# A change to a kernel

A Trainium2 kernel in raw Bass for eight cores. Each change is traced through the code before it is run; then its result is given, and at the end why.

## The inputs

From the reference program:

~~~python
D_MODEL = 1024
BATCH = 1
SEQ = 16384
DEPTH = 1
HEAD_DIM = 64
ATTN_GROUPS = ((128, 1), (512, 4), (2048, 16))
HEADS_PER_GROUP = 4
N_ATTN_HEADS = HEADS_PER_GROUP * len(ATTN_GROUPS)
ATTN_WIDTH = N_ATTN_HEADS * HEAD_DIM
ATTN_OUT_WIDTH = HEADS_PER_GROUP * HEAD_DIM
POOL_WINDOWS = (2, 4, 8, 16)
POOL_GROUP_WIDTH = D_MODEL // 16
POOL_WIDTH = POOL_GROUP_WIDTH * len(POOL_WINDOWS)
N_BRANCHES = 2
IN_WIDTH = 3 * ATTN_WIDTH + POOL_WIDTH + N_BRANCHES * D_MODEL
FFN_HIDDEN = -(-8 * D_MODEL // (3 * 256)) * 256
ROPE_THETA = 10000.0
EPS = 1e-6
NEG_INF = -1e30
kernel_name = "hybrid_dilated_attn_pool_gated_swiglu"
def setup_inputs(seed: int = 0) -> dict:
    key = jax.random.key(seed)
    ks = jax.random.split(key, 13)
    f32 = jnp.float32
    def w(k, shape, fan_in):
        return jax.random.normal(k, shape, f32) * (fan_in ** -0.5)
    def gain(k, n):
        return 1.0 + 0.1 * jax.random.normal(k, (DEPTH, n), f32)
    return {
        "x": jax.random.normal(ks[0], (BATCH, SEQ, D_MODEL), f32),
        "g_pre_mix": gain(ks[1], D_MODEL),
        "w_in": w(ks[2], (DEPTH, D_MODEL, IN_WIDTH), D_MODEL),
        "w_pool_mix": w(ks[3], (DEPTH, len(POOL_WINDOWS), POOL_GROUP_WIDTH, POOL_GROUP_WIDTH), POOL_GROUP_WIDTH),
        "pool_scale": gain(ks[4], POOL_WIDTH),
        "w_proj_attn": w(ks[5], (DEPTH, ATTN_OUT_WIDTH, D_MODEL), ATTN_OUT_WIDTH),
        "w_proj_pool": w(ks[6], (DEPTH, POOL_WIDTH, D_MODEL), POOL_WIDTH),
        "w_out": w(ks[7], (DEPTH, D_MODEL, D_MODEL), D_MODEL),
        "g_post_mix": gain(ks[8], D_MODEL),
        "g_pre_ffn": gain(ks[9], D_MODEL),
        "w_gate_up": w(ks[10], (DEPTH, D_MODEL, 2 * FFN_HIDDEN), D_MODEL),
        "w_down": w(ks[11], (DEPTH, FFN_HIDDEN, D_MODEL), FFN_HIDDEN),
        "g_post_ffn": gain(ks[12], D_MODEL),
    }
~~~

## The kernel

This version passes the check below. Parts that the changes do not touch are left out, as marked.

~~~python
import numpy as np
import concourse.bass as bass
import concourse.mybir as mybir
from concourse.bass_utils import run_bass_kernel_spmd
F32 = mybir.dt.float32
BF16 = mybir.dt.bfloat16
AF = mybir.ActivationFunctionType
ALU = mybir.AluOpType
NCORES = 8
S = 16384
D = 1024
T = S // NCORES
NT = T // 128
HT = 2048
FF = 2816
NJ = FF // 128
EPS = 1e-6
KB = 1024
DEBUG_TAPS = False
class Ev:
    __slots__ = ("sem", "val")
    def __init__(self, sem, val):
        self.sem = sem
        self.val = val
class Eng:
    def __init__(self, name):
        self.name = name
        self.ops = []
        self.meta = []
        self.sem = None
        self.count = 0
        self.seen = {}
    def wait(self, *evs):
        for ev in evs:
            if ev is None:
                continue
            if isinstance(ev, (list, tuple)):
                self.wait(*ev)
                continue
            key = id(ev.sem)
            if self.seen.get(key, 0) >= ev.val:
                continue
            self.seen[key] = ev.val
            sem, val = ev.sem, ev.val
            self.meta.append(("wait", id(sem), val))
            self.ops.append(lambda e, sem=sem, val=val: e.wait_ge(sem, val))
    def op(self, fn, waits=(), signal=True):
        self.wait(*waits)
        if signal:
            self.count += 1
            sem, val = self.sem, self.count
            self.meta.append(("inc", id(sem), 1))
            self.ops.append(lambda e, fn=fn, sem=sem: fn(e).then_inc(sem, 1))
            return Ev(sem, val)
        self.ops.append(lambda e, fn=fn: fn(e))
        return None
    def last(self):
        return Ev(self.sem, self.count) if self.count else None
    def dma(self, out, in_, dsem, waits=(), **kw):
        self.wait(*waits)
        dsem.count += 16
        sem = dsem.sem
        self.meta.append(("inc", id(sem), 16))
        self.ops.append(lambda e, out=out, in_=in_, sem=sem, kw=kw: e.dma_start(out=out, in_=in_, **kw).then_inc(sem, 16))
        return Ev(sem, dsem.count)
class DSem:
    def __init__(self, sem):
        self.sem = sem
        self.count = 0
class Prog:
# ... lines 71 to 76 left out
        self.sp = Eng("sync")
# ... lines 78 to 83 left out
    def new_sem(self, name):
        cm = self.nc.semaphore(name)
        h = cm.__enter__()
        self._ctx.append(cm)
        return h
    def dsem(self, name):
        return DSem(self.new_sem(name))
    def sb(self, name, shape, dtype, off):
        esz = 2 if dtype == BF16 else 4
        n = 1
        for s_ in shape[1:]:
            n *= s_
        assert off % 32 == 0, (name, off)
        assert off + n * esz <= ARENA_BYTES, (name, off, n * esz)
        self.nsb += 1
        return self.nc.alloc_sbuf_tensor_at("%s_%d" % (name, self.nsb), list(shape), dtype, offset=ARENA_BASE + off)
    def barrier(self):
        evs = [e.last() for e in self.cengs]
        for e in self.engs:
            e.wait(*evs)
# ... lines 104 to 130 left out
            def _(e):
                for f in self.pe.ops:
                    f(e)
            @block.scalar
            def _(e):
                for f in self.act.ops:
                    f(e)
            @block.vector
            def _(e):
                for f in self.dve.ops:
                    f(e)
            @block.gpsimd
            def _(e):
                for f in self.pool.ops:
                    f(e)
            @block.sync
            def _(e):
                for f in self.sp.ops:
                    f(e)
        for cm in reversed(self._ctx):
            cm.__exit__(None, None, None)
ARENA_BASE = 18432
ARENA_BYTES = 229376 - ARENA_BASE
class Ring:
    def __init__(self, items):
        self.items = list(items)
        self.free = [None] * len(self.items)
        self.i = 0
    def get(self):
        k = self.i % len(self.items)
        self.i += 1
        return k, self.items[k], self.free[k]
    def release(self, k, ev):
        self.free[k] = ev
def build_program(taps=(), stop_after=None):
    nc = bass.Bass("TRN2", target_bir_lowering=False)
    def din(name, shape, dt=F32):
        return nc.dram_tensor(name, list(shape), dt, kind="ExternalInput").ap()
# ... lines 169 to 184 left out
    cos_d = din("cost", [128, HT + T + 512])
    sin_d = din("sint", [128, HT + T + 512])
# ... lines 187 to 189 left out
    out_d = nc.dram_tensor("out", [T, D], F32, kind="ExternalOutput").ap()
    x1s_d = nc.dram_tensor("x1s", [T, D], F32, kind="Internal").ap()
    tap_d = {}
    for name, shape, dt in taps:
        tap_d[name] = nc.dram_tensor("tap_" + name, list(shape), dt, kind="ExternalOutput").ap()
    P = Prog(nc)
    pe, act, dve, pool, sp = P.pe, P.act, P.dve, P.pool, P.sp
    d_tap = P.dsem("d_tap")
    def tap(name, ap):
        if name not in tap_d:
            return
        P.barrier()
        nd = len(tap_d[name].shape)
        idx = tuple(slice(None) for _ in range(nd))
        evt = sp.dma(tap_d[name][idx], ap, d_tap)
        for e_ in P.engs:
            e_.wait(evt)
    def finish():
        P.barrier()
        P.run()
        pscm.__exit__(None, None, None)
        return nc
    pscm = nc.psum_tensor("ps", [128, 8, 512], F32)
    ps = pscm.__enter__()
    bank_free = [None] * 8
    o = 0
    def take(nbytes):
        nonlocal o
        r = o
        o += (nbytes + 63) // 64 * 64
        return r
# ... lines 221 to 236 left out
    R_HT = take(32 * KB)
    R_K = take(35328)
    R_Q = take(24 * KB)
    R_V = take(36480)
    R_W = take(24 * KB)
    R_WS = take(8 * KB)
    R_ST = take(17 * KB)
    R_ZT = take(8 * KB)
    R_YP = take(8 * KB)
    R_PT = take(4 * KB)
    R_END = o
    assert o + 4 * KB <= ARENA_BYTES, o
    hT = P.sb("hT", [128, 8, 2048], BF16, R_HT)
# ... lines 250 to 252 left out
    KOFF = [1920, 1536, 0]
    qT = P.sb("qT", [128, 6, 2048], BF16, R_Q)
    R_X = R_V + 8 * KB
    v_part = [(0, 16, P.sb("vA0", [128, 16, 4, 64], BF16, R_V)), (16, 48, P.sb("vA1", [128, 32, 4, 64], BF16, R_X)),
              (48, 69, P.sb("vA2", [128, 21, 4, 64], BF16, R_X + 16512))]
    def v_blk(blk):
        for lo, hi, t in v_part:
            if lo <= blk < hi:
                return t[:, blk - lo, :, :]
# ... lines 262 to 265 left out
    ev_ms4 = dve.op(lambda e: e.memset(wmixb[:, :, :], 0.0))
    pool.wait(ev_ms1)
    dve.wait(ev_const)
    wqk = P.sb("wqk", [128, 12, 8, 128], BF16, R_W)
    wvr = P.sb("wvr", [128, 3, 8, 256], BF16, R_YP)
    wu_t = [P.sb("wu%d" % i, [128, 8, 128], BF16, R_WS + i * 2 * KB) for i in range(2)]
    wld_ev = {}
    wld_sem = {}
    def wload(group, out, in_, waits=()):
        if group not in wld_sem:
            wld_sem[group] = P.dsem("d_w_" + group)
        wld_ev[group] = pool.dma(out, in_, wld_sem[group], waits=list(waits))
    def load_wk(g):
        for c in (6 + 2 * g, 7 + 2 * g):
            wload("wk%d" % g, wqk[:, c, :, :], wk_d[c - 6])
    def load_wv(g):
        wload("wv%d" % g, wvr[:, 2 - g, :, :], wv_d[g])
    def load_wq(g):
        for c in (2 * g, 2 * g + 1):
            wload("wq%d" % g, wqk[:, c, :, :], wq_d[c])
    wload("ident", ident[:, :], ident_d[:, :])
    pe.wait(wld_ev["ident"])
    ss_col = [0]
    rstd_mode = {"act": False}
    def rstd_chain(ev_ss, col):
        if rstd_mode["act"]:
            e1 = act.op(lambda e: e.activation(out=msA[:, col:col + 1], in_=ssA[:, col:col + 1], func=AF.Sqrt, scale=1.0 / D, bias=EPS), waits=[ev_ss])
            return dve.op(lambda e: e.reciprocal(out=rsA[:, col:col + 1], in_=msA[:, col:col + 1]), waits=[e1])
        e1 = pool.op(lambda e: e.tensor_scalar(out=msA[:, col:col + 1], in0=ssA[:, col:col + 1], scalar1=1.0 / D, scalar2=EPS,
                                               op0=ALU.mult, op1=ALU.add), waits=[ev_ss])
        e2 = pool.op(lambda e: e.tensor_tensor(out=rsA[:, col:col + 1], in0=msA[:, col:col + 1], in1=nhalf[:, :], op=ALU.pow), waits=[e1])
        return e2
    NXB = 10
    xst = [P.sb("xst%d" % i, [128, D], F32, (R_ST + i * 4 * KB) if i < 2 else (R_ZT + (i - 2) * 4 * KB)) for i in range(4)]
    xst += [P.sb("xst%d" % (4 + i), [128, D], F32, R_HT + i * 4 * KB) for i in range(NXB - 4)]
    xsb = [P.sb("xsb%d" % i, [128, D], BF16, R_ST + 8 * KB + i * 2 * KB) for i in range(2)]
# ... lines 302 to 304 left out
    def sq_accum(in_ap, col, waits, jl=None, st=None):
        jl = junks if jl is None else jl
        st = junk_st if st is None else st
        k = st["i"] % 2
        st["i"] += 1
        ev = act.op(lambda e: e.activation(out=jl[k][:, :], in_=in_ap, func=AF.Square, accum_out=ssA[:, col:col + 1]),
                    waits=list(waits) + [st["ev"][k]])
        st["ev"][k] = ev
        return ev
    d_x = [P.dsem("d_x%d" % i) for i in range(NXB + 4)]
    xst_free = [None] * (NXB + 4)
    xsb_free = [None, None, None]
    tr_ring = Ring([0, 1])
# ... lines 318 to 322 left out
    NTH = HT // 128
    hTf = P.sb("hTf", [128, 8, 1024], F32, R_HT)
    xld, xcol, xss, xrs, xsc, hev = {}, {}, {}, {}, {}, {}
    def x_buf(i):
        n = i - NTH
        if n < 0:
            return i % NXB, xst[i % NXB][:, :].rearrange("p (a b) -> p a b", a=2)
        if 4 <= n < 8:
            return NXB + n - 4, hTf[:, 2 * (n - 4):2 * (n - 4) + 2, 512:1024]
        return n % 4, xst[n % 4][:, :].rearrange("p (a b) -> p a b", a=2)
    def x_load(i):
        xb, buf = x_buf(i)
        src = xh[i * 128:(i + 1) * 128, :] if i < NTH else xo[(i - NTH) * 128:(i - NTH + 1) * 128, :]
        xld[i] = sp.dma(buf, src.rearrange("p (a b) -> p a b", a=2), d_x[xb], waits=[xst_free[xb]])
    def t_sq(i):
        col = xcol[i] = ss_col[0] % 48
        ss_col[0] += 1
        jk = junk_st["i"] % 2
        junk_st["i"] += 1
        ev = act.op(lambda e: e.activation(out=junks[jk][:, :].rearrange("p (a b) -> p a b", a=2), in_=x_buf(i)[1], func=AF.Square,
                                           accum_out=ssA[:, col:col + 1]), waits=[xld[i], junk_st["ev"][jk]])
        junk_st["ev"][jk] = ev
        if i < NTH:
            xrs[i] = rstd_chain(ev, col)
        else:
            xss[i] = act.op(lambda e: e.activation(out=msA[:, col:col + 1], in_=ssA[:, col:col + 1], func=AF.Sqrt, scale=1.0 / D, bias=EPS), waits=[ev])
    def t_rc(i):
        col = xcol[i]
        xrs[i] = dve.op(lambda e: e.reciprocal(out=rsA[:, col:col + 1], in_=msA[:, col:col + 1]), waits=[xss[i]])
    def t_xs(i, on_act):
        xb, buf = x_buf(i)
        b3, col = i % 3, xcol[i]
        dst = xsb[b3][:, :].rearrange("p (a b) -> p a b", a=2)
        if on_act:
            ev = act.op(lambda e: e.activation(out=dst, in_=buf, func=AF.Copy, scale=rsA[:, col:col + 1]), waits=[xrs[i], xsb_free[b3]])
        else:
            ev = dve.op(lambda e: e.tensor_scalar(out=dst, in0=buf, scalar1=rsA[:, col:col + 1], scalar2=None, op0=ALU.mult),
                        waits=[xrs[i], xsb_free[b3]])
        xst_free[xb] = ev
        xsc[i] = ev
    def t_tr(i):
        b3 = i % 3
        k_, bank, fr = tr_ring.get()
        psb = ps[:, bank, :].bitcast(BF16).rearrange("p (k t) -> p k t", k=8)
        pe.wait(xsc[i], fr)
        for k in range(8):
            ev_tr = pe.op(lambda e, k=k: e.transpose(out=psb[:, k, :], in_=xsb[b3][:, k * 128:(k + 1) * 128], identity=ident[:, :]),
                          signal=(k == 7))
        xsb_free[b3] = ev_tr
        dst, c0 = (hTs, i % 8 * 128) if i < NTH else (hT, (i - NTH) * 128)
        if i >= NTH:
            ew = [xsc[t] for t in (range(6, NTH) if i < NTH + 8 else range(NTH + 4, NTH + 8))]
        else:
            ew = [str_pe.get(i - 8), str_pe.get(("k", i // 4 - 2)), ev_hc.get(i - 8)]
        ev_ev = dve.op(lambda e: e.tensor_tensor(out=dst[:, :, c0:c0 + 128], in0=psb,
                                                 in1=gpre[:, :].unsqueeze(2).to_broadcast([128, 8, 128]), op=ALU.mult), waits=[ev_tr] + ew)
        tr_ring.release(k_, ev_ev)
        bank_free[bank] = ev_ev
        hev[i] = ev_ev
    def t_hc(i):
        c0, c1 = i % 8 * 128, 128 * (i % 4) + 32 * (i // 4)
        ev_hc[i] = act.op(lambda e: e.activation(out=hTc[:, :, c1:c1 + 32], in_=hTs[:, :, c0 + 96:c0 + 128], func=AF.Copy), waits=[hev[i]])
    pj_ring = Ring([2, 3, 4, 5, 6, 7])
    def proj_fm(wfn, rhsfn, n, extra_waits=()):
        k_, bank, fr = pj_ring.get()
        pe.wait(fr, bank_free[bank], *extra_waits)
        ev = None
        for k in range(8):
            ev = pe.op(lambda e, k=k: e.matmul(ps[:, bank, 0:n], lhsT=wfn(k), rhs=rhsfn(k), start=(k == 0), stop=(k == 7)),
                       signal=(k == 7))
        return k_, bank, ev
    RS = R_V + 8 * KB
    cs = [[P.sb("cos%d" % i, [128, 512], F32, off), P.sb("sin%d" % i, [128, 512], F32, off + 2 * KB)] for i, off in enumerate((RS, RS + 4 * KB, R_V, R_V + 4 * KB))]
    qb_t = [P.sb("qb%d" % i, [128, 512], BF16, RS + 8 * KB + i * KB) for i in range(2)]
    t1_t = [P.sb("t1_%d" % i, [128, 512], F32, RS + 10 * KB + i * 2 * KB) for i in range(2)]
    assert RS + 16 * KB <= R_X + 16512
    t2_t = [P.sb("t2b_%d" % i, [128, 512], F32, R_WS + 4 * KB + i * 2 * KB) for i in range(2)]
    d_cs = [P.dsem("d_cs%d" % i) for i in range(4)]
    cs_free = [None] * 4
    cs_left = [0] * 4
    def load_tables(b, col0, nuse):
        assert cs_left[b] == 0
        cs_left[b] = nuse
        sp.dma(cs[b][0][:, :], cos_d[:, col0:col0 + 512], d_cs[b], waits=[cs_free[b]])
        return b, sp.dma(cs[b][1][:, :], sin_d[:, col0:col0 + 512], d_cs[b])
    DIL = (1, 4, 16)
    def q_dst(c, b):
        g = c // 2
        if g == 0:
            return qT[:, c, b * 512:(b + 1) * 512]
        n = 512 // DIL[g]
        return qT[:, c, :].rearrange("p (r L) -> p r L", r=DIL[g])[:, :, b * n:(b + 1) * n]
    def k_dst(g, pr, e0, n):
        if g == 0:
            return kT[0][:, pr, e0 - KOFF[0]:e0 - KOFF[0] + n]
        j0 = (e0 - KOFF[g]) // DIL[g]
        return kT[g][:, pr, :].rearrange("p (r L) -> p r L", r=DIL[g])[:, :, j0:j0 + n // DIL[g]]
    rope_state = {"pending": None, "u": 0, "qb_free": [None, None], "t1_free": [None, None], "t2_free": [None, None]}
    def rope_flush():
        pd = rope_state["pending"]
        rope_state["pending"] = None
        if pd is None:
            return
        (ub, n, g, bankA, kA, evA, ev_qb, csb, t0, ev_cs, dst) = pd
        kB, bankB, frB = pj_ring.get()
        ev_rot = pe.op(lambda e: e.matmul(ps[:, bankB, 0:n], lhsT=rotm[:, :], rhs=qb_t[ub][:, 0:n], start=True, stop=True),
                       waits=[ev_qb, frB, bank_free[bankB], wld_ev["rotm"]])
        rope_state["qb_free"][ub] = ev_rot
        def form(t):
            return t.rearrange("p (r j) -> p r j", r=16) if g == -3 else t
        def tab_ap(j):
            return cs[csb][j][:, :].rearrange("p (r j) -> p r j", r=16)[:, :, 24:32] if g == -3 else cs[csb][j][:, t0:t0 + n]
        ev_t1 = dve.op(lambda e: e.tensor_tensor(out=form(t1_t[ub][:, 0:n]), in0=form(ps[:, bankA, 0:n]), in1=tab_ap(0), op=ALU.mult),
                       waits=[evA, ev_qb, ev_cs, rope_state["t1_free"][ub]])
        ev_t2 = dve.op(lambda e: e.tensor_tensor(out=form(t2_t[ub][:, 0:n]), in0=form(ps[:, bankB, 0:n]), in1=tab_ap(1), op=ALU.mult),
                       waits=[ev_rot, rope_state["t2_free"][ub]])
        pj_ring.release(kA, ev_t1)
        bank_free[bankA] = ev_t1
        pj_ring.release(kB, ev_t2)
        bank_free[bankB] = ev_t2
        cs_free[csb] = ev_t2
        cs_left[csb] -= 1
        i0, i1 = t1_t[ub][:, 0:n], t2_t[ub][:, 0:n]
        if g == -1:
            i0, i1 = (t.rearrange("p (r j) -> p r j", r=4) for t in (i0, i1))
        elif g == -2:
            i0, i1 = (t.rearrange("p (s j) -> p s j", s=4) for t in (i0, i1))
        elif g:
            i0, i1 = (t.rearrange("p (j r) -> p r j", r=DIL[g]) for t in (i0, i1))
        ev_o = pool.op(lambda e: e.tensor_tensor(out=dst, in0=i0, in1=i1, op=ALU.add), waits=[ev_t1, ev_t2])
        rope_state["t1_free"][ub] = ev_o
        rope_state["t2_free"][ub] = ev_o
        rope_state["out"] = ev_o
    def rope_unit(chunk, src, n, g, tab, dst, waits, t0=0):
        u = rope_state["u"]
        rope_state["u"] += 1
        ub = u % 2
        k_, bank, ev = proj_fm(lambda k: wqk[:, chunk, k, :], lambda k: src[:, k, :], n, waits)
        ev_qb = act.op(lambda e: e.activation(out=qb_t[ub][:, 0:n], in_=ps[:, bank, 0:n], func=AF.Copy),
                       waits=[ev, rope_state["qb_free"][ub]])
        rope_flush()
        rope_state["pending"] = (ub, n, g, bank, k_, ev, ev_qb, tab[0], t0, tab[1], dst)
    def v_block(wv_tile, g, tok_ap_fn, blk, extra_waits=(), evac="act"):
        k_, bank, fr = pj_ring.get()
        pe.wait(fr, bank_free[bank], *extra_waits)
        ev = None
        for k in range(8):
            ev = pe.op(lambda e, k=k: e.matmul(ps[:, bank, 0:256], lhsT=tok_ap_fn(k), rhs=wv_tile[:, 2 - g, k, :], start=(k == 0), stop=(k == 7)),
                       signal=(k == 7))
        src = ps[:, bank, 0:256].rearrange("p (h d) -> p h d", h=4)
        if evac == "act":
            ev2 = act.op(lambda e: e.activation(out=v_blk(blk), in_=src, func=AF.Copy), waits=[ev])
        else:
            ev2 = dve.op(lambda e: e.tensor_copy(out=v_blk(blk), in_=src), waits=[ev])
        pj_ring.release(k_, ev2)
        bank_free[bank] = ev2
        return ev2
    def blk_idx(g, s_, m):
        if g == 0:
            return 48 if m == 0 else 31 + m
        if g == 1:
            return 49 + s_ if m == 0 else 16 + 4 * s_ + (m - 1)
        return 53 + s_ if m == 0 else s_
    def k_stream(q, pr):
        c0 = q % 2 * 512
        dst = kT[2][:, pr, :].rearrange("p (r L) -> p r L", r=16)[:, 4 * q:4 * q + 4, 0:128]
        rope_unit(10 + pr, hTs[:, :, c0:c0 + 512], 512, -1, tab_h[q], dst, [wld_ev["wk2"], [hev[t] for t in range(4 * q, 4 * q + 4)]])
        str_pe[("k", q)] = pe.last()
    def v_stream(r):
        c0 = r % 8 * 128
        v_block(wvr, 2, lambda k: hTs[:, k, c0:c0 + 128], blk_idx(2, r, 0), extra_waits=[wld_ev["wv2"], hev[r]], evac="act" if r % 4 == 0 else "dve")
        str_pe[r] = pe.last()
    def k_halo(g, pr):
        if g:
            dst = kT[1][:, pr, :].rearrange("p (s L) -> p s L", s=4)[:, :, 0:128]
            rope_unit(8 + pr, hTc, 512, -2, tab_n, dst, [wld_ev["wk1"], ev_hc[NTH - 1]])
        else:
            rope_unit(6 + pr, hTd, 128, -3, tab_n, kT[0][:, pr, 0:128], [wld_ev["wk0"], ev_hd])
    def v_halo(g, r, evac):
        fn = (lambda k: hTc[:, k, 128 * r:128 * r + 128]) if g else (lambda k: hTd[:, k, :])
        v_block(wvr, g, fn, blk_idx(g, r, 0), extra_waits=[wld_ev["wv%d" % g], ev_hc[NTH - 1], ev_hd], evac=evac)
    own = NTH
    own_k = [0, 0]
    def own_tick(batch):
# ... lines 507 to 510 left out
        if lo <= k - 1 < hi:
            t_rc(own + k - 1)
        if lo <= k - 3 < hi:
            t_tr(own + k - 3)
        if lo <= k - 2 < hi:
            n = k - 2
            t_xs(own + n, n % 2 == 0 or n > 3)
            if 8 <= n < 12:
                x_load(own + n + 4)
        if batch and k < 8:
            x_load(own + k + 4)
        if k < hi:
            t_sq(own + k)
    warm = act.op(lambda e: e.activation(out=msA[:, 0:1], in_=nhalf[:, :], func=AF.Square), waits=[ev_ms1])
    for i in range(6):
# ... lines 526 to 533 left out
    for s_ in range(NTH + 8):
        i = s_ - 2
        if 0 <= i < NTH:
# ... lines 537 to 541 left out
            if i == 11:
                tab_own = load_tables(3, HT, 12)
            if i == 13:
                tab_n = load_tables(2, HT + T, 4)
        if 0 <= s_ - 3 < NTH:
            t_tr(s_ - 3)
# ... lines 548 to 553 left out
        if s_ >= 9 and s_ % 4 == 1 and s_ <= 21:
            rope_flush()
            if s_ <= 13:
                tab_h.append(load_tables((s_ - 9) // 4, 1024 + 128 * (s_ - 9), 2))
        if 18 <= s_ < 22:
            if s_ == 18:
                xst_free[NXB:] = [[xsc[t] for t in range(6, NTH)]] * 4
            x_load(NTH + s_ - 14)
        if s_ < NTH:
# ... lines 563 to 567 left out
    ev_hd = act.op(lambda e: e.activation(out=hTd[:, :, :].rearrange("p k (r j) -> p k r j", j=8), in_=hTc[:, :, :].rearrange("p k (r j) -> p k r j", j=32)[:, :, :, 24:32],
                                          func=AF.Copy), waits=[ev_hc[NTH - 1]])
    ev_hu = act.op(lambda e: e.activation(out=hTu[:, :, :].rearrange("p k (q s) -> p k s q", s=4), in_=hTc[:, :, 31:512:32].rearrange("p k (s q) -> p k s q", s=4),
                                          func=AF.Copy), waits=[ev_hc[NTH - 1]])
    def u_halo(c):
        k_, bank, ev = proj_fm(lambda k: wu_t[c][:, k, :], lambda k: hTu[:, k, :], 16, [wld_ev["wu"], ev_hu])
        ev2 = dve.op(lambda e: e.tensor_copy(out=uh[:, c, :], in_=ps[:, bank, 0:16]), waits=[ev])
        pj_ring.release(k_, ev2)
        bank_free[bank] = ev2
    L = 2064
    LH = 1040
    Xc = [P.sb("X0", [128, L], F32, R_ST + 8256), P.sb("X1", [128, L], F32, R_ST)]
    Yc = [P.sb("Y0", [128, LH], F32, R_X + 8 * KB), P.sb("Y1", [128, LH], F32, R_ST + 8256)]
    Zc = [P.sb("Z0", [128, LH], F32, R_X + 8 * KB + 4160), P.sb("Z1", [128, LH], F32, R_ST + 8256 + 4160)]
    assert R_ST + 8256 + 8320 <= R_ZT and R_X + 8 * KB + 8320 <= R_X + 16512
    zT = P.sb("zT", [128, 2, 2048], BF16, R_ZT)
    ypool = zT
    ev_X = [[], []]
    def u_unit(c, b):
        k_, bank, ev = proj_fm(lambda k: wu_t[c][:, k, :], lambda k: hT[:, k, b * 512:(b + 1) * 512], 512)
        ev2 = act.op(lambda e: e.activation(out=Xc[c][:, 16 + b * 512:16 + (b + 1) * 512], in_=ps[:, bank, 0:512], func=AF.Copy),
                     waits=[ev])
        pj_ring.release(k_, ev2)
        bank_free[bank] = ev2
        ev_X[c].append(ev2)
    rope_ev = {}
    tick_at = {0: (1, 5, 7, 9), 1: (0, 2, 4, 6, 8, 9, 10)}
    for b in range(4):
        tab = tab_own
        order = (10, 11, 8, 9, 6, 7, 4, 5, 2, 3, 0, 1) if b < 3 else (10, 4, 11, 5, 8, 2, 9, 3, 6, 0, 7, 1)
        for n, c in enumerate(order):
            g = c // 2 % 3
            dst = q_dst(c, b) if c < 6 else k_dst(g, c % 2, HT + b * 512, 512)
            rope_unit(c, hT[:, :, b * 512:(b + 1) * 512], 512, g, tab, dst,
                      [wld_ev["w%s%d" % ("q" if c < 6 else "k", g)], [hev[own + 4 * b + t] for t in range(4)]])
            rope_ev[order[n - 1]] = rope_state["out"]
            if n == 0 and b < 3:
                tab_own = load_tables(b % 2, HT + (b + 1) * 512, 12)
            if n in tick_at.get(b, ()):
                own_tick(1)
            if b == 0 and n == 3:
                for pr in range(2):
                    k_halo(1, pr)
                    own_tick(1)
                for r in range(4):
                    v_halo(1, r, "dve")
                    if r == 1:
                        rope_flush()
                    if r % 2:
                        own_tick(1)
            if b == 0 and n == 5:
                for pr in range(2):
                    k_halo(0, pr)
                v_halo(0, 0, "dve")
                for c2 in range(2):
                    wload("wu", wu_t[c2][:, :, :], wu_d[c2])
            if b == 1 and n == 5:
                for c2 in range(2):
                    u_halo(c2)
                wload("masks", masks[:, :, :], masks_d[:, :, :])
                for g in range(4):
                    c, hf = g // 2, g % 2
                    wload("wmix", wmixb[64 * hf:64 * hf + 64, c, 64 * hf:64 * hf + 64], wmix_d[g, :, :], waits=[ev_ms4])
            if b == 1 and n == 11:
                act.wait(pe.last())
                dve.wait(pe.last(), act.last())
                for c2 in range(2):
                    ev_X[c2].append(dve.op(lambda e, c2=c2: e.tensor_copy(out=Xc[c2][:, 0:16], in_=uh[:, c2, :])))
            if b > 1 and n % 3 == 2:
                u_unit(b - 2, n // 3)
    assert own_k == [7, 15]
    rope_flush()
    rope_ev[order[-1]] = rope_state["out"]
    ev_qk = pe.last()
    ev_rope = [ev_qk, dve.last(), pool.last(), ev_const]
    def window_half(eng, c, hh):
        Y, Z, X, t0 = Yc[c], Zc[c], Xc[c], 1024 * hh
        n = 4 if c else 2
        st = {}
        def y1():
            st[0] = eng.op(lambda e: e.tensor_tensor(out=Y[:, 1:LH], in0=X[:, t0 + 1:t0 + LH], in1=X[:, t0:t0 + LH - 1], op=ALU.add),
                           waits=ev_X[c] + [ev_z0 if c else None, ev_wz[c]])
        def z1():
            p0 = 0 if c else 64
            st[1] = eng.op(lambda e: e.tensor_tensor(out=Z[p0:128, 3:LH], in0=Y[p0:128, 3:LH], in1=Y[p0:128, 1:LH - 2], op=ALU.add), waits=[st[0]])
        def y2():
            st[2] = eng.op(lambda e: e.tensor_tensor(out=Y[:, 7:LH], in0=Z[:, 7:LH], in1=Z[:, 3:LH - 4], op=ALU.add), waits=[st[1]])
        def z2():
            st[3] = eng.op(lambda e: e.tensor_tensor(out=Z[64:128, 15:LH], in0=Y[64:128, 15:LH], in1=Y[64:128, 7:LH - 8], op=ALU.add), waits=[st[2]])
        def mean(p0):
            S = Z if p0 else Y
            p1 = p0 + 64
            ev = dve.op(lambda e: e.scalar_tensor_tensor(out=zT[p0:p1, c, t0:t0 + 1024], in0=S[p0:p1, 16:LH], scalar=invw[p0:p1, c:c + 1],
                                                         in1=X[p0:p1, t0 + 16:t0 + LH], op0=ALU.mult, op1=ALU.subtract), waits=[st[n - 1]])
            if hh == 0:
                ev = dve.op(lambda e: e.tensor_tensor(out=S[p0:p1, 16:32], in0=S[p0:p1, 16:32], in1=invc[p0:p1, c, :], op=ALU.mult), waits=[ev])
                ev = dve.op(lambda e: e.tensor_tensor(out=zT[p0:p1, c, 0:16], in0=S[p0:p1, 16:32], in1=X[p0:p1, 16:32], op=ALU.subtract), waits=[ev])
            ev_wz[c] = ev
        return [y1, z1, y2, z2][:n], [lambda: mean(0), lambda: mean(64)]
    ev_z0 = []
    ev_wz = [None, None]
    def v_own(g, s_, m, evac="act"):
        if g == 0:
            cols = slice((m - 1) * 128, m * 128)
        elif g == 1:
            cols = slice(512 * (m - 1) + s_, 512 * m, 4)
        else:
            cols = slice(s_, 2048, 16)
        v_block(wvr, g, lambda k: hT[:, k, cols], blk_idx(g, s_, m), evac=evac)
    def pool_mix(c, b):
        k_, bank, fr = pj_ring.get()
        ev = pe.op(lambda e: e.matmul(ps[:, bank, 0:512], lhsT=wmixb[:, c, :], rhs=zT[:, c, b * 512:(b + 1) * 512], start=True, stop=True),
                   waits=[fr, bank_free[bank], wld_ev["wmix"], ev_wz[c]])
        ev2 = act.op(lambda e: e.activation(out=ypool[:, c, b * 512:(b + 1) * 512], in_=ps[:, bank, 0:512], func=AF.Copy,
                                            scale=pscale[:, c:c + 1]), waits=[ev])
        pj_ring.release(k_, ev2)
        bank_free[bank] = ev2
    acc = P.sb("acc", [128, 2, 2, 2048], F32, R_W)
    PT = [P.sb("PT%d" % i, [128, 2, 512], BF16, off) for i, off in enumerate((R_END, R_END + 2 * KB, R_X + 6 * KB, R_YP))]
    pt_free = [None] * 4
    def pt_slot(u):
        return u % 3 if u < 18 or u % 3 < 2 else 3
    s_ring = Ring([(0, 1), (2, 3)])
    o_ring = Ring([4, 5])
    pj_ring = Ring([6, 7])
    dve.wait(wld_ev["masks"])
    def kcol(g, s_, slot, prev):
        m = 0 if prev else 1
        if g == 0:
            kb = 4 * s_ + slot + m
            return slice(kb * 128, (kb + 1) * 128), blk_idx(0, 0, kb)
        if g == 1:
            return slice(s_ * 640 + 128 * (slot + m), s_ * 640 + 128 * (slot + m + 1)), blk_idx(1, s_, slot + m)
        r = 4 * s_ + slot
        return slice(r * 256 + 128 * m, r * 256 + 128 * (m + 1)), blk_idx(2, r, m)
    def att_scores(u):
        g, s_, half, pr = units[u]
        ks, (b0, b1), frS = s_ring.get()
        pe.wait(frS, bank_free[b0], bank_free[b1], rope_ev[2 * g + pr], rope_ev[6 + 2 * g + pr])
        for sl in range(2):
            slot = 2 * half + sl
# ... lines 709 to 717 left out
        ev_e = act.op(lambda e: e.activation(out=PT[k3][:, :, :], in_=ps[:, b0:b0 + 2, :], func=AF.Exp, scale=0.125), waits=[ev, pt_free[k3]])
        s_ring.release(ks, ev_e)
        bank_free[b0] = ev_e
        bank_free[b1] = ev_e
        mv = 2 if g == 2 else ((3 if g else 1) if half == 0 and (g or s_ == 0) else 0)
        att_ev[u] = dve.op(lambda e: e.tensor_tensor(out=PT[k3][:, :, :], in0=PT[k3][:, :, :], in1=masks[:, mv, :].unsqueeze(1).to_broadcast([128, 2, 512]),
                                                     op=ALU.mult), waits=[ev_e])
    def att_apply(u):
        g, s_, half, pr = units[u]
        k3 = pt_slot(u)
        ko, bank, frO = o_ring.get()
# ... lines 729 to 742 left out
        pt_free[k3] = ev
        src = ps[:, bank, :].rearrange("p (n t) -> p n t", n=2)
        if g == 0:
            t0 = s_ * 512 + half * 256
            dst = acc[:, :, pr, t0:t0 + 256]
        elif g == 1:
            dst = acc[:, :, pr, s_ + 1024 * half:1024 * (half + 1):4]
        else:
            src = ps[:, bank, :].rearrange("p (n r a) -> p n r a", n=2, r=2)
            r0 = 4 * s_ + 2 * half
            dst = acc[:, :, pr, :].rearrange("p n (a r) -> p n r a", r=16)[:, :, r0:r0 + 2, :]
        if g == 2:
            ev2 = act.op(lambda e: e.activation(out=dst, in_=src, func=AF.Copy), waits=[ev] + (ev_rope if u == 0 else []))
            acc0[0] = ev2
        else:
            ev2 = dve.op(lambda e: e.tensor_tensor(out=dst, in0=src, in1=dst, op=ALU.add), waits=[ev, acc0[0]])
            if g == 0 and half:
                acc_ev[(pr, s_)] = ev2
        o_ring.release(ko, ev2)
        bank_free[bank] = ev2
    units = [(g, s_, half, pr) for g in (2, 1, 0) for s_ in range(4) for half in range(2) for pr in range(2)]
# ... lines 764 to 769 left out
    def norm_inv(b):
        tok = slice(b * 512, (b + 1) * 512)
        ev_ln = act.op(lambda e: e.activation(out=acc[:, 1, :, tok], in_=acc[:, 1, :, tok], func=AF.Ln), waits=[acc_ev[(0, b)], acc_ev[(1, b)]])
        norm_ev[b] = act.op(lambda e: e.activation(out=acc[:, 1, :, tok], in_=acc[:, 1, :, tok], func=AF.Exp, scale=-1.0), waits=[ev_ln])
    def norm_mul(b):
        tok = slice(b * 512, (b + 1) * 512)
        ev_oT[b] = dve.op(lambda e: e.tensor_tensor(out=oT2[:, :, tok], in0=acc[:, 0, :, tok], in1=acc[:, 1, :, tok], op=ALU.mult),
                          waits=[norm_ev[b], acc_ev[(0, b)], acc_ev[(1, b)], ev_q2])
# ... lines 778 to 790 left out
    def gate_mm():
        n = len(ev_gate)
        h, k, bank = n // 8, n % 8, 6 + n // 8
        if k == 0:
            pe.wait(bank_free[bank], wg_ev[0])
        ev_gate.append(pe.op(lambda e: e.matmul(ps[:, bank, :], lhsT=wgs[0][:, h, k, :], rhs=hT[:, k, 0:512], start=(k == 0), stop=(k == 7)), signal=(k == 7)))
    for u in range(-1, len(units) + 2):
# ... lines 798 to 818 left out
        for _ in range({45: 3, 46: 3, 47: 3, 48: 4, 49: 3}.get(u, 0)):
# ... lines 820 to 825 left out
        if u == 36:
            wg_ev = [pool.dma(wgs[i][:, :, :, :], wg_d[i], d_wg[i], waits=[ev_wz[1]]) for i in range(2)]
            pool.dma(wpa[:, :, :], wpa_d[:, :, :], d_wm2, waits=[ev_g2])
            ev_wp = pool.dma(wpp[:, :, :], wpp_d[:, :, :], d_wm2)
        if u in (38, 42, 47):
# ... lines 831 to 856 left out
    for c in range(8):
        wb = c % 2
        ev_wg = wg_ev[c]
        if 1 <= c < 7:
            wg_ev.append(pool.dma(wgs[(c + 1) % 2][:, :, :, :], wg_d[c + 1], d_wg[(c + 1) % 2], waits=[wg_free[(c + 1) % 2]]))
        if c == 1:
            pool.wait(*ev_oT.values())
            for k in range(8):
                ev_wo = pool.dma(wout[:, k, :], wout_d[:, k, :], d_wo)
            ev_gp = sp.dma(gpost[:, :], gpost_d[:, :], P.dsem("d_gpost"), waits=list(ev_oT.values()))
        for b in range(4):
            ub = mu % 2
# ... lines 869 to 891 left out
            eb = act.op(lambda e, ub=ub, b2=b2: e.activation(out=sgp[ub][:, :], in_=ps[:, b2, :], func=AF.Sigmoid), waits=[e2])
            em1 = dve.op(lambda e, ub=ub, b3=b3: e.tensor_tensor(out=m1[ub][:, :], in0=ps[:, b3, :], in1=sga[ub][:, :], op=ALU.mult), waits=[ea, e3, m_free[ub]])
            em2 = dve.op(lambda e, ub=ub, b4=b4: e.tensor_tensor(out=m2[ub][:, :], in0=ps[:, b4, :], in1=sgp[ub][:, :], op=ALU.mult), waits=[eb, e4])
            sg_free[ub] = em2
            mring.release(km, em2)
            for bb in (b1, b2, b3, b4):
                bank_free[bb] = em2
            eo = pool.op(lambda e, ub=ub, c=c, tok=tok: e.tensor_tensor(out=mT[:, c, tok], in0=m1[ub][:, :], in1=m2[ub][:, :], op=ALU.add), waits=[em1, em2])
            m_free[ub] = eo
            ev_mT[b] = eo
# ... lines 902 to 923 left out
    def pair_ap(pr_):
        return ps[:, pr_[0]:pr_[0] + 2, :].rearrange("p a b -> p (a b)")
    x1_store_ev = {}
    h2_ev = {}
    def wout_stage1(i):
        b = i % 4
        ev_x = sp.dma(xin[b][:, :], xo[i * 128:(i + 1) * 128, :], d_xi[b], waits=[xin_free[b]] + ev_merge)
        kp, pr_, frp = pair_ring.get()
        pe.wait(frp, bank_free[pr_[0]], bank_free[pr_[1]], ev_wo, ev_mT[i // 4])
        ev = None
        for hf in range(2):
            for k in range(8):
                ev = pe.op(lambda e, k=k, hf=hf, pr_=pr_: e.matmul(ps[:, pr_[0] + hf, :], lhsT=mT[:, k, i * 128:(i + 1) * 128], rhs=wout[:, k, hf * 512:(hf + 1) * 512],
                                                                  start=(k == 0), stop=(k == 7)), signal=(k == 7 and hf == 1))
        return (i, b, kp, pr_, ev, ev_x)
    def norm_part(pr_, ev_mm, col, gvec, ev_g, b):
        yap = pair_ap(pr_)
        ev_sq = sq_accum(yap, col, [ev_mm], junks2, junk_st2)
        ev_rs = rstd_chain(ev_sq, col)
        ev_t = dve.op(lambda e: e.scalar_tensor_tensor(out=tb[b][:, :], in0=yap, scalar=rsA[:, col:col + 1], in1=gvec[:, :], op0=ALU.mult, op1=ALU.mult),
                      waits=[ev_rs, tb_free[b], ev_g])
        return ev_t
    def add_part(ev_t, xres, ev_xres, outbuf, out_free, b):
        ev_o = pool.op(lambda e: e.tensor_tensor(out=outbuf[:, :], in0=tb[b][:, :], in1=xres[:, :], op=ALU.add), waits=[ev_t, ev_xres, out_free])
        tb_free[b] = ev_o
        return ev_o
    def norm_res(pr_, ev_mm, col, gvec, ev_g, xres, ev_xres, outbuf, out_free, b):
        ev_t = norm_part(pr_, ev_mm, col, gvec, ev_g, b)
        ev_o = add_part(ev_t, xres, ev_xres, outbuf, out_free, b)
        return ev_t, ev_o
    def wout_stage2a(st):
        (i, b, kp, pr_, ev_mm, ev_x) = st
        col = ss_col[0] % 48
        ss_col[0] += 1
        ev_t = norm_part(pr_, ev_mm, col, gpost, ev_gp, i % 3)
        pair_ring.release(kp, ev_t)
        bank_free[pr_[0]] = ev_t
        bank_free[pr_[1]] = ev_t
        return (i, b, ev_t, ev_x)
    def wout_stage2add(st):
        (i, b, ev_t, ev_x) = st
        xb = i % 3
        ev_o = add_part(ev_t, xin[b], ev_x, x1b[xb], x1b_free[xb], i % 3)
        xin_free[b] = ev_o
        ev_st = sp.dma(x1s_d[i * 128:(i + 1) * 128, :], x1b[xb][:, :], d_x1o[xb], waits=[ev_o])
        x1_store_ev[i] = ev_st
        return (i, xb, ev_o, ev_st)
    def wout_stage2b1(st):
        (i, b, ev_o, ev_st) = st
        col2 = ss_col[0] % 48
        ss_col[0] += 1
        ev_sq = sq_accum(x1b[b][:, :], col2, [ev_o], junks2, junk_st2)
        ev_rs = rstd_chain(ev_sq, col2)
        return (i, b, ev_st, col2, ev_rs)
    def wout_stage2b2(st):
        (i, b, ev_st, col2, ev_rs) = st
        b2 = i % 2
        ev_xs = dve.op(lambda e: e.tensor_scalar(out=xs2[b2][:, :], in0=x1b[b][:, :], scalar1=rsA[:, col2:col2 + 1], scalar2=None, op0=ALU.mult),
                       waits=[ev_rs, xs2_free[b2]])
        x1b_free[b] = [ev_xs, ev_st]
        return (i, b2, ev_xs)
    def wout_stage2tr(st):
        (i, b2, ev_xs) = st
        k_, bank, fr = tr_ring2.get()
# ... lines 988 to 996 left out
        bank_free[bank] = ev_ev
# ... lines 998 to 1039 left out
    def issue_gu(idx):
        hf, j = loads[idx]
        b = idx % 3
        ld_ev[idx] = pool.dma(wgu[b][:, :, :, :], wgu_d[j], d_gu[b], waits=[gu_free[b], ev_wout])
    ld_ev[0], ld_ev[1] = boot_ev
    def last_tile(pr_, evh, xres, ev_x, b):
# ... lines 1046 to 1049 left out
        for h2 in range(2):
# ... lines 1051 to 1055 left out
            ev_a = pool.op(lambda e, h2=h2, add=add: e.tensor_scalar(out=msA[:, c0 + h2:c0 + h2 + 1], in0=ssA[:, c0 + h2:c0 + h2 + 1], scalar1=1.0 / D, scalar2=add,
                                                                     op0=ALU.mult, op1=ALU.add), waits=[ev_sq, ev_a])
        ev_r = pool.op(lambda e: e.tensor_tensor(out=rsA[:, c0:c0 + 1], in0=msA[:, c0 + 1:c0 + 2], in1=nhalf[:, :], op=ALU.pow), waits=[ev_a])
        for h2 in range(2):
            ev_o = dve.op(lambda e, h2=h2: e.scalar_tensor_tensor(out=obuf[b][:, half[h2]], in0=tb[b][:, half[h2]], scalar=rsA[:, c0:c0 + 1],
                                                                  in1=xres[:, half[h2]], op0=ALU.mult, op1=ALU.add), waits=[ev_r, evz, ev_x, obuf_free[b]])
            out_evs.append(sp.dma(out_d[T - 128:T, half[h2]], obuf[b][:, half[h2]], d_last[h2], waits=[ev_o]))
    d_last = [P.dsem("d_last%d" % i) for i in range(2)]
    def wgu_buf(idx):
        return wgu_boot[idx] if idx < 2 else wgu[idx % 3]
    ev_ff = [None, None]
    for hf in range(2):
        for j in range(NJ):
# ... lines 1069 to 1075 left out
            for b in range(2):
# ... lines 1077 to 1084 left out
                for k in range(8):
                    e2 = pe.op(lambda e, k=k, wbuf=wbuf, bb=bb, tok=tok: e.matmul(ps[:, bb, :], lhsT=wbuf[:, 1, k, :], rhs=hT[:, k, tok], start=(k == 0), stop=(k == 7)),
                               signal=(k == 7))
                if b == 1:
                    gu_free[wb] = e2
                if hf == 0 and fu <= 6:
                    wout_step(NT + fu - 1)
                    if fu == 1:
                        issue_gu(2)
                        pool.dma(wdn[:, 0, :], wdn_d[:, 0, :], d_wd)
                    if fu == 5:
                        obuf_free = [x1b_free[0], x1b_free[1]]
                es = act.op(lambda e, ub=ub, ba=ba: e.activation(out=sa[ub][:, :], in_=ps[:, ba, :], func=AF.Silu), waits=[e1, sa_free[ub]])
                ef = dve.op(lambda e, ub=ub, bb=bb, j=j, b=b: e.tensor_tensor(out=ffT[:, j, b * 512:(b + 1) * 512], in0=ps[:, bb, :], in1=sa[ub][:, :], op=ALU.mult),
                            waits=[es, e2])
                sa_free[ub] = ef
                ev_ff[b] = ef
                ab_ring.release(ka, ef)
                bank_free[ba] = ef
                bank_free[bb] = ef
        if hf == 0:
            issue_gu(NJ + 2)
        for il in range(8):
            i = hf * 8 + il
            b = i % 2
            ev_x1 = sp.dma(xin[b][:, :], x1s_d[i * 128:(i + 1) * 128, :], d_x1i[b], waits=[xin_free[b], x1_store_ev[i]])
            kp, pr_, frp = pair_ring2.get()
            pe.wait(frp, bank_free[pr_[0]], bank_free[pr_[1]], ev_wd, ev_ff[il // 4])
# ... lines 1113 to 1124 left out
            ss_col[0] += 1
            ev_t, ev_o = norm_res(pr_, ev, col, gfin, ev_gf, xin[b], ev_x1, obuf[b], obuf_free[b], b)
            pair_ring2.release(kp, ev_t)
            bank_free[pr_[0]] = ev_t
            bank_free[pr_[1]] = ev_t
            xin_free[b] = ev_o
            ev_out = sp.dma(out_d[i * 128:(i + 1) * 128, :], obuf[b][:, :], d_out[b], waits=[ev_o])
            obuf_free[b] = ev_out
            out_evs.append(ev_out)
# ... lines 1134 to 1139 left out
def _rope_tables():
    half = 32
    inv_freq = 10000.0 ** (-(np.arange(half, dtype=np.float64) * 2.0 / 64.0))
    pos = np.arange(-HT, S, dtype=np.float64)
    ang = pos[:, None] * inv_freq[None, :]
    cos = np.cos(ang).astype(np.float32)
    sin = np.sin(ang).astype(np.float32)
    d = np.arange(128) % 64
    i = d % 32
    sgn = np.where(d < 32, -1.0, 1.0).astype(np.float32)
    C = np.ascontiguousarray(cos[:, i].T)
    Sn = np.ascontiguousarray((sin[:, i] * sgn[None, :]).T)
    return C, Sn
_PROG_CACHE = {}
def _host_inputs(x, g_pre_mix, w_in, w_pool_mix, pool_scale, w_proj_attn, w_proj_pool, w_out,
# ... lines 1155 to 1158 left out
    def chunks(wcols, n):
        nc_ = wcols.shape[1] // n
        return np.ascontiguousarray(wcols.reshape(8, 128, nc_, n).transpose(2, 1, 0, 3))
# ... lines 1162 to 1175 left out
    wgu = np.ascontiguousarray(np.stack([wa, wb], axis=2))
    wdn = np.ascontiguousarray(np.asarray(w_down, f)[0].reshape(NJ, 128, D).transpose(1, 0, 2))
    def fm(g):
        return np.ascontiguousarray(np.asarray(g, f).reshape(8, 128).T)
    gpre = fm(g_pre_mix[0])
    gffn = fm(g_pre_ffn[0])
    gpost = np.ascontiguousarray(np.broadcast_to(np.asarray(g_post_mix, f)[0][None, :], (128, D)))
    gfin = np.ascontiguousarray(np.broadcast_to(np.asarray(g_post_ffn, f)[0][None, :], (128, D)))
    pscale = np.ascontiguousarray(np.asarray(pool_scale, f)[0].reshape(2, 128).T)
    wins = np.array([2, 4, 8, 16], dtype=f)
    wpart = wins[(np.arange(256) // 64)]
    invw = np.ascontiguousarray((1.0 / wpart).astype(f).reshape(2, 128).T)
    C, Sn = _rope_tables()
    ident = np.eye(128, dtype=f)
    rotm = np.zeros((128, 128), f)
    for dd in range(128):
        base = (dd // 64) * 64
        rotm[base + ((dd % 64) + 32) % 64, dd] = 1.0
    kk = np.arange(128)[:, None]
    qq = np.arange(128)[None, :]
    mC = (kk <= qq).astype(f)
    mP = (kk >= qq).astype(f)
    common = dict(wq=wq, wk=wk, wv=wv, wu=wu, wg=wg, wmix=wmix, wpa=wpa, wpp=wpp, wout=wout, wgu=wgu, wdn=wdn,
                  gpost=gpost, gfin=gfin, ident=ident, rotm=rotm)
    in_maps = []
    for c in range(NCORES):
        mH = mP if c > 0 else np.zeros_like(mP)
        mHq = mH.reshape(32, 4, 128).transpose(1, 0, 2).reshape(128, 128)
        mHr = mH.reshape(8, 4, 4, 128).transpose(2, 1, 0, 3).reshape(128, 128)
        masks = np.stack([np.concatenate([mC, mC, m0, m1], axis=1) for m0, m1 in ((mP, mP), (mHr, mP), (mH, mH), (mHq, mP))], axis=1)
        xo = x[c * T:(c + 1) * T]
        xh_ = x[c * T - HT:c * T] if c > 0 else np.zeros((HT, D), f)
        xh_ = xh_.reshape(128, 16, D).transpose(1, 0, 2).reshape(HT, D)
        tab = [t[:, c * T:c * T + HT + T] for t in (C, Sn)]
        tab = [np.concatenate([t[:, :HT].reshape(128, 128, 16).transpose(0, 2, 1).reshape(128, HT), t[:, HT:], t[:, 1536:HT].reshape(128, 32, 4, 4).transpose(0, 3, 2, 1).reshape(128, 512)], axis=1) for t in tab]
        tpos = np.arange(16, dtype=f) + c * T
        cnt = np.minimum(tpos[None, :] + 1.0, wpart[:, None])
        invc = np.ascontiguousarray((1.0 / cnt).astype(f).reshape(2, 128, 16).transpose(1, 0, 2))
        m = dict(common)
        m.update(xh=np.ascontiguousarray(xh_), xo=np.ascontiguousarray(xo), masks=masks, cpk=np.concatenate([gpre, gffn, pscale, invw, invc.reshape(128, 32)], axis=1),
                 cost=np.ascontiguousarray(tab[0]), sint=np.ascontiguousarray(tab[1]))
        in_maps.append(m)
    return in_maps
def kernel(x, g_pre_mix, w_in, w_pool_mix, pool_scale, w_proj_attn, w_proj_pool, w_out,
           g_post_mix, g_pre_ffn, w_gate_up, w_down, g_post_ffn):
    in_maps = _host_inputs(x, g_pre_mix, w_in, w_pool_mix, pool_scale, w_proj_attn, w_proj_pool, w_out,
                           g_post_mix, g_pre_ffn, w_gate_up, w_down, g_post_ffn)
    nc = build_program()
    res = run_bass_kernel_spmd(nc, in_maps, core_ids=list(range(NCORES)))
    out = np.concatenate([np.asarray(r["out"], np.float32) for r in res.results], axis=0)
    return out.reshape(1, S, D)
~~~

## The check

Each version is built for the chip and then run in the instruction-level simulator with its race detector on. The run must end, and the outputs must be finite and agree with the reference within bounds. A version can fail by a data race, a semaphore race, a deadlock, NaN or inf, wrong values, a read of memory that it has not written, or a refusal by the build. The simulator fills memory that was never written with NaN and refuses most reads of bytes that still belong to an earlier tile.

## Change 1, to the kernel above

~~~diff
--- before.py
+++ after.py
@@ -462,6 +462,39 @@
                        waits=[ev, rope_state["qb_free"][ub]])
         rope_flush()
         rope_state["pending"] = (ub, n, g, bank, k_, ev, ev_qb, tab[0], t0, tab[1], dst)
+    sw_tiles = [(R_V, R_V + 4 * KB), (R_ZT, R_ZT + 4 * KB), (R_WS + 4 * KB, R_V + 6 * KB), (RS + 8 * KB, RS + 12 * KB)]
+    t12_t = [P.sb("t12_%d" % i, [128, 2, 512], F32, o12) for i, (o12, _) in enumerate(sw_tiles)]
+    t2s_t = [P.sb("t2s_%d" % i, [128, 512], F32, o2) for i, (_, o2) in enumerate(sw_tiles)]
+    cs12 = [P.sb("cs12_%d" % i, [128, 2, 512], F32, RS + i * 4 * KB) for i in range(2)]
+    d_sw = [P.dsem("d_sw%d" % i) for i in range(4)]
+    sw_free = [None] * 4
+    sw_count = [0]
+    def rope_swap(chunk, src, g, tab, dst, waits):
+        i = sw_count[0] % 4
+        if sw_count[0] == 0:
+            sw_free[1] = [xst_free[2], xst_free[3]]
+        elif sw_count[0] == 1:
+            sw_free[2] = list(rope_state["t2_free"])
+            sw_free[3] = [rope_state["qb_free"], rope_state["t1_free"], rope_state["t2_free"]]
+        sw_count[0] += 1
+        csb, ev_cs = tab
+        k_, bank, ev = proj_fm(lambda k: wqk[:, chunk, k, :], lambda k: src[:, k, :], 512, waits)
+        rope_flush()
+        ev_t = dve.op(lambda e: e.tensor_tensor(out=t12_t[i][:, :, :], in0=ps[:, bank, :].unsqueeze(1).to_broadcast([128, 2, 512]), in1=cs12[csb][:, :, :], op=ALU.mult),
+                      waits=[ev, ev_cs, sw_free[i]])
+        pj_ring.release(k_, ev_t)
+        bank_free[bank] = ev_t
+        cs_free[csb] = ev_t
+        cs_left[csb] -= 1
+        for p0 in (0, 32, 64, 96):
+            p1 = p0 ^ 32
+            ev_sw = sp.dma(t2s_t[i][p0:p0 + 32, :], t12_t[i][p1:p1 + 32, 1, :], d_sw[i], waits=[ev_t])
+        i0, i1 = t12_t[i][:, 0, :], t2s_t[i][:, :]
+        if g:
+            i0, i1 = (t.rearrange("p (j r) -> p r j", r=DIL[g]) for t in (i0, i1))
+        ev_o = pool.op(lambda e: e.tensor_tensor(out=dst, in0=i0, in1=i1, op=ALU.add), waits=[ev_t, ev_sw])
+        sw_free[i] = ev_o
+        return ev_o
     def v_block(wv_tile, g, tok_ap_fn, blk, extra_waits=(), evac="act"):
         k_, bank, fr = pj_ring.get()
         pe.wait(fr, bank_free[bank], *extra_waits)
@@ -598,9 +631,11 @@
         for n, c in enumerate(order):
             g = c // 2 % 3
             dst = q_dst(c, b) if c < 6 else k_dst(g, c % 2, HT + b * 512, 512)
-            rope_unit(c, hT[:, :, b * 512:(b + 1) * 512], 512, g, tab, dst,
-                      [wld_ev["w%s%d" % ("q" if c < 6 else "k", g)], [hev[own + 4 * b + t] for t in range(4)]])
-            rope_ev[order[n - 1]] = rope_state["out"]
+            ew = [wld_ev["w%s%d" % ("q" if c < 6 else "k", g)], [hev[own + 4 * b + t] for t in range(4)]]
+            if b < 2:
+                rope_unit(c, hT[:, :, b * 512:(b + 1) * 512], 512, g, tab, dst, ew)
+            else:
+                rope_ev[c] = rope_swap(c, hT[:, :, b * 512:(b + 1) * 512], g, tab, dst, ew)
             if n == 0 and b < 3:
                 tab_own = load_tables(b % 2, HT + (b + 1) * 512, 12)
             if n in tick_at.get(b, ()):
@@ -636,9 +671,8 @@
             if b > 1 and n % 3 == 2:
                 u_unit(b - 2, n // 3)
     assert own_k == [7, 15]
-    rope_flush()
-    rope_ev[order[-1]] = rope_state["out"]
     ev_qk = pe.last()
+    act.wait(sw_free[0])
     ev_rope = [ev_qk, dve.last(), pool.last(), ev_const]
     def window_half(eng, c, hh):
         Y, Z, X, t0 = Yc[c], Zc[c], Xc[c], 1024 * hh
@@ -1206,7 +1240,9 @@
         xo = x[c * T:(c + 1) * T]
         xh_ = x[c * T - HT:c * T] if c > 0 else np.zeros((HT, D), f)
         xh_ = xh_.reshape(128, 16, D).transpose(1, 0, 2).reshape(HT, D)
-        tab = [t[:, c * T:c * T + HT + T] for t in (C, Sn)]
+        tab = [t[:, c * T:c * T + HT + T].copy() for t in (C, Sn)]
+        for t in tab[1:]:
+            t[:, HT + 1024:HT + T] = -t[:, HT + 1024:HT + T]
         tab = [np.concatenate([t[:, :HT].reshape(128, 128, 16).transpose(0, 2, 1).reshape(128, HT), t[:, HT:], t[:, 1536:HT].reshape(128, 32, 4, 4).transpose(0, 3, 2, 1).reshape(128, 512)], axis=1) for t in tab]
         tpos = np.arange(16, dtype=f) + c * T
         cnt = np.minimum(tpos[None, :] + 1.0, wpart[:, None])
~~~

### Trace

1. The hunks in order.
   - New tiles `t12_t` (4 KiB) and `t2s_t` (2 KiB), four pairs, over R_V, R_ZT, R_WS and RS. `cs12` is a second name for `cs[0]` and `cs[1]`. `d_sw` adds four DMA semaphores.
   - `rope_swap`: eight matmuls, one DVE product of [128,2,512], four SBUF-to-SBUF DMAs and one pool add.
   - The loop uses `rope_unit` for b 0 and 1, `rope_swap` for b 2 and 3. `rope_ev[c]` comes directly from the swap.
   - The final `rope_flush` and its `rope_ev` line go; `act.wait(sw_free[0])` arrives.
   - Host: sin is negated in columns HT+1024 to HT+T.

2. Arithmetic. The old form gives q[d]·C[d] + q[d^32]·Sn[d], because `rotm` has a 1 at row d^32 of column d. The new form multiplies before moving, giving q[p^32]·S'[p^32] at partition p. `sgn` makes Sn[p^32] = -Sn[p], so S' = -Sn is needed. The negated columns are own tokens 1024 to 2047, exactly b 2 and 3. Halo tables come from `[:HT]` and `[1536:HT]`, untouched, and `.copy()` keeps one core's negation out of the next core's slice. `p0 ^ 32` maps 0, 32, 64, 96 to 32, 0, 96, 64. Values agree, and q stays fp32 where it was rounded to bf16.

3. Tables. `cs[i]` has cos at RS+4K·i and sin 2 KiB above, so `cs12[i][:,0]` and `[:,1]` match. The b=2 table is loaded at b=1 into buffer 1, the b=3 table at b=2 into buffer 0. Does `assert cs_left[b] == 0` hold at b=2, n=0? Buffer 0 served b=1 with 12 uses, the last still pending; `rope_swap` calls `rope_flush()` before `load_tables`, so it reaches 0 and `cs_free[0]` is that unit's `ev_t2`. It holds. Each swap decrements once: 12 for each table.

4. Legality. The DVE product reads one PSUM operand, 512 fp32 of one bank with a zero-step middle dimension, and one SBUF operand, and writes fp32 SBUF. The Trainium skill's PSUM page allows one tensor input from PSUM. The DMAs are fp32 to fp32 without a cast, [32,512] on both sides, partitions in dim 0. The pool add touches only SBUF. All offsets are multiples of 32 inside regions already allocated.

5. Semaphores. Each use of tile i adds 4×16 = 64 to `d_sw[i]`. Pool waits 64 the first time, 128 the second, 384 on the sixth. Can a partial set meet the wait? Only all four full increments total 64, and the next four DMAs wait for an `ev_t` that waited for the preceding pool add. The shared-semaphore hazard described in the DMA page of the Trainium skill needs a wait below the issued total; none exists.

6. First writes of the tiles.
   - Tile 0, swap 0: R_V..+4K was `cs[2]`, R_V+4K..+6K the cos of `cs[3]`. Both had DVE readers, and the last `cs[3]` reader was flushed at b=1, n=0. The product waits for `ev`, whose matmuls waited for a DVE bank release later than those reads, and the DMA waits on the product. Ordered.
   - Tile 1: R_ZT held `xst[2]` and `xst[3]`. `sw_free[1]` takes both `xst_free` entries, the ACT scales of own tiles 14 and 15, placed in b=1. ACT's squares precede them.
   - Tile 2: `t12` covers both `t2_t`. The list is copied in the second call, after swap 0 flushed the last pending unit, so it includes unit 59-24 = 35's add. `t2s` is on the sin of `cs[3]`, dead likewise.
   - Tile 3: RS+8K..14K covers both `qb_t` and both `t1_t`. The nested lists hold PE's rotation events and pool's add events; `Eng.wait` recurses through lists.

7. Reuse. Swap 4 writes tile 0 again and waits for swap 0's `ev_o`, which waited for both `ev_t` and the full DMA count. So the DMA's read of `t12` and pool's reads are finished. Swap 23, the last, uses tile 3 and waits for swap 19. PSUM is read only by DVE; `bank_free` is `ev_t`, which follows that read.

8. Queue order and deadlock. SP issues swap 0's DMAs, then b=3's tables. The former need DVE, which needs buffer 1's tables, issued earlier on SP. Pool waits for SP's DMAs, which never wait for a later pool op. No cycle appears.

9. `rope_ev`. The b=3 order puts chunks 10 and 4 at swaps 12 and 13 and the last chunk, 1, at 23. Every chunk gets a b=3 pool event, a higher value on the same semaphore than its earlier writes. Nothing is pending at the end, since swap 0 emptied it; the removed flush is harmless.

10. Who next writes the tile bytes? `acc` is 32 KiB over R_W and R_WS, hence over tile 2's `t12`. Its first write waits `ev_rope`, with `pool.last()` = swap 23. Ordered.

11. `Y0` lies at R_X+8K for 4160 bytes, over tile 3. Previously it also covered 64 bytes of `t1_t[1]`, which the last unit (u = 59, slot 1) read on pool. The working code therefore had to put `y1` after the last pool add, and swap 23 replaces that add. The engine and start of the window calls are in omitted lines. `zT` over tile 1 is written by `mean`, after that chain for c=0; c=1 has `ev_z0`. No printed line breaks this.

12. `vA0` at R_V, 512 bytes per block: blocks 0 to 11 lie on tile 0, last read by swap 20. `act.wait(sw_free[0])` is exactly swap 20's pool event. Blocks 12 to 15 lie on tile 2's `t2s`, R_V+6K, last read by swap 22, which this wait does not reach. Does ACT write them too early? Its first `att_apply` copy waits `pool.last()`, covering everything after it. Blocks 12 to 15 hold group 2's r = 12 to 15, first consumed at s_=3, units 12 and on. The `v_own` schedule is omitted, so an issue before unit 0's apply cannot be shown or excluded. A DVE evacuation before the first mask product would also miss swap 20, but `v_own` defaults to ACT.

13. `PT[2]` at R_X+6K lies over `cs[1]`'s sin, last read by swap 11. ACT has waited for swap 20 before its first exp. Removing the `qb` copies from ACT loses only waits on PE. `Xc` is still protected by `act.wait(pe.last())` at b=1, n=11.

14. Weighing. Signs, aliases, counts and reuse close on printed lines. The riskiest new access is the DMA write of `t2s_t[2]` against V blocks 12 to 15; `ev_rope` on the first apply closes it if those blocks are evacuated afterwards, as their late use suggests. Should that fail, a data race would be met first. The forecast is a pass.

Verdict before the run: it passes the check (chance of passing: 77 in 100).

### Result

The version read memory that it had not written, or went out of bounds.

~~~text
RuntimeError: Attempt to read data for sbuf tensor cs12_1_67_109 (id: 72) accessed memory that's potentially conflicting with
  - cos1_46_88 (line 99, 
~~~

## Trying a fix

The message refuses a read of `cs12_1` (id 72), the second tile of `cs12`, because its bytes still belong to `cos1`; the text is cut after "line 99,". Both start at RS+4 KiB, so the addresses agree and the owner does not. At b=1, n=0 `load_tables(1, ...)` fills the b=2 table through `cs[1][0]` and `cs[1][1]`. At b=2, swap 0 has csb=1, and its DVE product reads `cs12[csb]`, through which nothing was ever written. That read, in the change's `rope_swap`, set it off; step 3 compared only offsets. The sine half has the same fault, and so has b=3: its table goes through `cs[0]` and is read through `cs12[0]`. Both later loads therefore have to write the halves of `cs12`. Loading there keeps the single double-width product, which separate reads through `cs` would split. Halo, own b=0 and b=1 tables are still read through `cs` and stay there.

~~~diff
--- before.py
+++ after.py
@@ -401,9 +401,10 @@
     cs_free = [None] * 4
     cs_left = [0] * 4
-    def load_tables(b, col0, nuse):
+    def load_tables(b, col0, nuse, swap=False):
+        dst = [cs12[b][:, j, :] if swap else cs[b][j][:, :] for j in range(2)]
         assert cs_left[b] == 0
         cs_left[b] = nuse
-        sp.dma(cs[b][0][:, :], cos_d[:, col0:col0 + 512], d_cs[b], waits=[cs_free[b]])
-        return b, sp.dma(cs[b][1][:, :], sin_d[:, col0:col0 + 512], d_cs[b])
+        sp.dma(dst[0], cos_d[:, col0:col0 + 512], d_cs[b], waits=[cs_free[b]])
+        return b, sp.dma(dst[1], sin_d[:, col0:col0 + 512], d_cs[b])
     DIL = (1, 4, 16)
     def q_dst(c, b):
@@ -638,5 +639,5 @@
                 rope_ev[c] = rope_swap(c, hT[:, :, b * 512:(b + 1) * 512], g, tab, dst, ew)
             if n == 0 and b < 3:
-                tab_own = load_tables(b % 2, HT + (b + 1) * 512, 12)
+                tab_own = load_tables(b % 2, HT + (b + 1) * 512, 12, b > 0)
             if n in tick_at.get(b, ()):
                 own_tick(1)
~~~

The loads at b=1 and b=2 now write all of `cs12[1]` and `cs12[0]` before their 12 products read them. Addresses, `cs_free` waits and semaphore counts stay as they were, and no space is added. The remaining risk was hidden by the early stop: V blocks 12 to 15 over `t2s_t[2]` depend on a left-out schedule, since `act.wait(sw_free[0])` reaches only swap 20. A pass is the likelier outcome. Chance of passing: 80 in 100.

The patched version passed the check.

The run confirms that loading both later tables through `cs12` satisfies the refusal; the patched version was not run on a chip. Addresses, waits and data stay as they were, so the patch only quiets the check. It gives up nothing: the swap and its double-width product remain. The printed code shows no other such place among the new tiles, since `t12_t` and `t2s_t` are written under their own names. The schedule behind V blocks 12 to 15 remains unseen.

## Why change 1 failed

The check's own rule decides: most reads of bytes that still belong to an earlier tile are refused, this product's among them, by allocated tensor and not by address or event. Before the change, `load_tables` wrote and `tab_ap` read through the same `cs` tensors.

A chip would likely read the right tables (not run): `ev_cs` counts both table DMAs, and the Trainium skill's DMA page says the data has landed at the full increment.

The trace in hindsight. Step 3 went wrong. It says "so `cs12[i][:,0]` and `[:,1]` match", which proves that the bytes coincide and stops there. It assumed that a second allocation may read what another allocation wrote. Step 1 had already called `cs12` "a second name", and step 14 then closed "aliases" without a further test.

The check's printed rule and a search for a write through `cs12` would have settled it. The same search clears the other new tiles: `t12_t` is written by the DVE product and `t2s_t` by the swap DMAs, each under its own name before it is read.

The recounts in steps 5 and 6 hold: six uses per tile end at 384, and the last old-form unit is 35. Step 12's possible race on V blocks 12 to 15 stays open on the printed lines. The patched version has the same arrangement there, and the check reported nothing; that settles nothing about a chip.

To carry over. When a change reads existing SBUF bytes through a newly allocated tensor that overlaps them, find the writes made through that tensor to all the bytes that it reads, before it reads them. Equal addresses and correct semaphore waits do not satisfy this checker.
